# A change to a kernel

A Trainium2 kernel in Tile. Each change is traced through the code before it is run; then its result is given, and at the end why.

## The inputs

From the reference program:

~~~python
D_MODEL = 1024
BATCH = 1
SEQ = 2048
DEPTH = 2
GRID_W = 64
CHUNK = 128
Q_BLOCK = 128
D_A = D_MODEL // 2
H_A = 8
HD_A = D_A // H_A
D_B = D_MODEL // 2
HEAD_DIM = 64
H_B = D_B // HEAD_DIM
KV_HEADS = 2
Q_PER_KV = H_B // KV_HEADS
D_KV = KV_HEADS * HEAD_DIM
ROPE_AXIS_DIM = HEAD_DIM // 2
ROPE_THETA = 10000.0
EPS = 1e-6
SPLITS = (D_A, D_A, D_A, D_B, D_KV, D_KV, D_B)
D_IN = sum(SPLITS)
D_MIX = D_A + D_B
kernel_name = "hybrid_gmlp_axial_gqa_encoder"
_drawn_inputs = setup_inputs
def setup_inputs(seed: int = 0) -> dict:
    key = jax.random.key(seed)
    ks = jax.random.split(key, 12)
    f32 = jnp.float32
    x = jax.random.normal(ks[0], (BATCH, SEQ, D_MODEL), f32)
    w_in = jax.random.normal(ks[1], (DEPTH, D_MODEL, D_IN), f32) * D_MODEL ** -0.5
    w_out = jax.random.normal(ks[2], (DEPTH, D_MIX, D_MODEL), f32) * D_MIX ** -0.5
    pre_g = 1.0 + 0.05 * jax.random.normal(ks[3], (DEPTH, D_MODEL), f32)
    post_g = 1.0 + 0.05 * jax.random.normal(ks[4], (DEPTH, D_MODEL), f32)
    ln_a_g = 1.0 + 0.05 * jax.random.normal(ks[5], (DEPTH, D_A), f32)
    ln_a_b = 0.02 * jax.random.normal(ks[6], (DEPTH, D_A), f32)
    spatial_w = jax.random.normal(ks[7], (DEPTH, H_A, CHUNK, CHUNK), f32) * CHUNK ** -0.5
    spatial_b = 1.0 + 0.05 * jax.random.normal(ks[8], (DEPTH, H_A, CHUNK), f32)
    q_norm_g = 1.0 + 0.05 * jax.random.normal(ks[9], (DEPTH, HEAD_DIM), f32)
    k_norm_g = 1.0 + 0.05 * jax.random.normal(ks[10], (DEPTH, HEAD_DIM), f32)
    return {"x": x, "w_in": w_in, "w_out": w_out, "pre_g": pre_g, "post_g": post_g,
            "ln_a_g": ln_a_g, "ln_a_b": ln_a_b, "spatial_w": spatial_w, "spatial_b": spatial_b,
            "q_norm_g": q_norm_g, "k_norm_g": k_norm_g}
def setup_inputs(seed=0):
    import zlib
    import numpy as np
    out = dict(_drawn_inputs(seed))
    spreads = {}
    factors = {'ln_a_b': 3.579, 'q_norm_g': 8.0, 'k_norm_g': 8.0}
    for name, (base, spread) in spreads.items():
        noise = np.random.default_rng([zlib.crc32(name.encode()), seed]).standard_normal(out[name].shape)
        drawn = base * np.exp(spread * noise) if base else spread * noise
        out[name] = __import__('jax').numpy.asarray(drawn.astype(out[name].dtype))
    for name, factor in factors.items():
        out[name] = (out[name] * factor).astype(out[name].dtype)
    return out
~~~

## The kernel

This version passes the check below. Parts that the changes do not touch are left out, as marked.

~~~python
from contextlib import ExitStack
import concourse.bass as bass
import concourse.tile as tile
from concourse import bass_utils, mybir
from concourse.bass import ds, ts
from concourse.masks import make_identity
from concourse._compat import with_exitstack
F32 = mybir.dt.float32
F32R = mybir.dt.float32r
F16 = mybir.dt.float16
I32 = mybir.dt.int32
AF = mybir.ActivationFunctionType
ALU = mybir.AluOpType
AX = mybir.AxisListType
PSUM = bass.MemoryType.PSUM
DRAM = bass.MemoryType.DRAM
P = 128
D = 1024
ND = D // P
GRP = 512
TPG = GRP // P
NH = 8
HD = 64
NKV = 2
EPS = 1e-6
WB = 256
C_U, C_VA, C_GA, C_Q, C_K, C_GB = 0, 512, 1024, 1536, 2048, 2304
RSQRT_MAGIC = float(0x5F3759DF)
EXP_SHIFT = 4.1588830833596715
EXP_BITS = 0x7F800000
V_TOP = float(268 << 23)
NORM_SCALE = -8192.0 / D ** 0.5
@with_exitstack
def encoder(ctx: ExitStack, tc, x, w_in, w_out, pre_g, post_g, ln_a_g, ln_a_b,
            spatial_w, spatial_b, q_norm_g, k_norm_g, rope, out):
    nc = tc.nc
    S = x.shape[1]
    DEPTH = w_in.shape[0]
    NT = S // P
    NG = S // GRP
    HN = 2
    HALF = min(2, NG)
    const = ctx.enter_context(tc.tile_pool(name="const", bufs=1))
    big = ctx.enter_context(tc.tile_pool(name="big", bufs=6))
    wp = ctx.enter_context(tc.tile_pool(name="wp", bufs=6))
    fp = ctx.enter_context(tc.tile_pool(name="fp", bufs=10))
    rowp = ctx.enter_context(tc.tile_pool(name="rowp", bufs=5))
    lay = ctx.enter_context(tc.tile_pool(name="lay", bufs=1))
    small = ctx.enter_context(tc.tile_pool(name="small", bufs=2))
    psum = ctx.enter_context(tc.tile_pool(name="psum", bufs=1, space=PSUM))
    dram = ctx.enter_context(tc.tile_pool(name="dram", bufs=1, space=DRAM))
    def big_t(shape, name, dt=F32R):
        return big.tile(shape, dt, name=name, tag="big")
    def w_t(shape, name, dt=F32R):
        return wp.tile(shape, dt, name=name, tag="w")
    def f_t(name, n=GRP, dt=F32):
        return fp.tile([P, n], dt, name=name, tag="f")
    def row_t(name, shape=(P, D), dt=F32):
        return rowp.tile(list(shape), dt, name=name, tag="row")
    def ps_t(name):
        return psum.tile([P, GRP], F32, name=name, tag="ps", bufs=7)
    class Pinned:
        def __init__(self, engine):
            self.engine = engine
        def __getattr__(self, name):
            call = getattr(self.engine, name)
            def f(*args, **kw):
                return tc.keep_in_program_order(call(*args, **kw))
            return f
    PE, ACT, DVE, POOL = Pinned(nc.tensor), Pinned(nc.scalar), Pinned(nc.vector), Pinned(nc.gpsimd)
    ident = const.tile([P, P], F32, name="ident")
    make_identity(nc, ident)
    ones1 = const.tile([1, P], F32, name="ones1")
    nc.vector.memset(ones1, 1.0)
    two = const.tile([P, 32], F32, name="two")
# ... lines 76 to 79 left out
    one_h = const.tile([P, 32], F16, name="one_h")
    nc.vector.memset(one_h, 1.0)
    shift = const.tile([P, 1], F32, name="shift")
    nc.vector.memset(shift, EXP_SHIFT)
    ws_d = dram.tile([P, 2, NH * P], F32, name="ws_d")
    xn_d = [[dram.tile([P, D], F32, name=f"xn_{l}_{t}") for t in range(NT)] for l in range(DEPTH - 1)]
    q_d = [dram.tile([NH, 2, HD, GRP], F16, name=f"q_d{g}") for g in range(NG)]
    m_d = [dram.tile([NH, GRP], F16, name=f"m_d{g}") for g in range(NG)]
    gb_d = [dram.tile([P, TPG, NH * HD], F32, name=f"gb_d{g}") for g in range(NG)]
    y_d = [dram.tile([P, ND, 2, GRP], F32, name=f"y_d{g}") for g in range(NG)]
    h_d = [dram.tile([P, D], F32, name=f"h_d{t}") for t in range(HN * TPG)]
    a_d = [dram.tile([P, D], F32, name=f"a_d{j}") for j in range(TPG)]
    z_d = [dram.tile([P, 4, GRP], F32, name=f"z_d{g}") for g in range(NG)]
    def x_src(l, t):
        return x[0, t * P:(t + 1) * P, :] if l == 0 else xn_d[l - 1][t]
    def x_dst(l, t):
        return out[0, t * P:(t + 1) * P, :] if l == DEPTH - 1 else xn_d[l][t]
    def rsqrt_steps(ms, n, tag, v):
        y = small.tile([P, n], F32, name="rs_y", tag=f"rs_y{tag}")
        t = small.tile([P, n], F32, name="rs_t", tag=f"rs_t{tag}")
        steps = [lambda: v.tensor_scalar(y.bitcast(I32), ms.bitcast(I32), -0.5, RSQRT_MAGIC, ALU.mult, ALU.add)]
        for _ in range(3):
            steps += [lambda: v.tensor_tensor(t, y, y, ALU.mult),
                      lambda: v.scalar_tensor_tensor(t, t, -0.5, ms, ALU.mult, ALU.mult),
                      lambda: v.scalar_tensor_tensor(y, t, 1.5, y, ALU.add, ALU.mult)]
        return y, steps
    def rsqrt_row_steps(ss, z, tag, v):
        m = small.tile([P, 1], F32, name="rs_m", tag=f"rs_m{tag}")
        t = small.tile([P, 1], F32, name="rs_t", tag=f"rs_t{tag}")
        steps = [lambda: v.tensor_scalar(m, ss[:, 0:1], ss[:, 1:2], D * EPS, ALU.add, ALU.add),
                 lambda: v.tensor_scalar(z.bitcast(I32), m.bitcast(I32), -0.5, RSQRT_MAGIC, ALU.mult, ALU.add)]
        for c in (-3.0, -12.0, -768.0):
            steps += [lambda: v.tensor_scalar(t, z, z, m, ALU.mult, ALU.mult),
                      lambda c=c: v.tensor_scalar(z, t, c, z, ALU.add, ALU.mult)]
        return steps
    def rsqrt(ms, n, tag):
        y, steps = rsqrt_steps(ms, n, tag, nc.vector)
        for f in steps:
            f()
        return y
    class Obj:
        pass
    class Background:
        def __init__(self):
            self.now = 0
            self.jobs = []
        def add(self, delay, f):
            self.jobs.append((self.now + delay, f))
            self.jobs.sort(key=lambda j: j[0])
        def tick(self):
            self.now += 1
            for _ in range(2):
                if self.jobs and self.jobs[0][0] <= self.now:
                    self.jobs.pop(0)[1]()
        def flush(self):
            while self.jobs:
                self.jobs.pop(0)[1]()
    sums = psum.tile([P, GRP], F32, name="sums")
    bg = Background()
    PASSES = ((0, 0), (0, 1), (1, 0))
    class Project:
        def __init__(self, l):
            self.l = l
            self.stores = []
        def begin(self):
            self.g_pre = lay.tile([P, ND], F32, name="g_pre", bufs=2)
            raw = self.load_w([C_K])
            nc.sync.dma_start(self.g_pre, pre_g[self.l].rearrange("(t p) -> p t", p=P))
            self.w_kv = self.split_w(raw)
        def gains(self):
            l = self.l
            self.two = lay.tile([P, 32], F32, name="two_v")
            self.gain_q = lay.tile([P, 2, HD], F32, name="gain_q")
            self.gain_k = lay.tile([P, 2, HD], F32, name="gain_k")
# ... lines 154 to 159 left out
            top = small.tile([P, 2, 2], F32, name="g_top")
            e = small.tile([P, 2], F32, name="g_exp")
            inv = small.tile([P, 2], F32, name="g_inv")
            for i, gain in enumerate((self.gain_q, self.gain_k)):
                nc.vector.tensor_reduce(top[:, i, 0:1], gain[:, 0], AX.X, ALU.max)
                nc.vector.tensor_reduce(top[:, i, 1:2], gain[:, 0], AX.X, ALU.min, negate=True)
            nc.vector.tensor_tensor(e, top[:, :, 0], top[:, :, 1], ALU.max)
            ei = e.bitcast(I32)
            nc.vector.tensor_scalar(ei, ei, EXP_BITS, None, ALU.bitwise_and)
            nc.vector.tensor_scalar(ei, ei, float(97 << 23), float(157 << 23), ALU.max, ALU.min)
            nc.vector.tensor_scalar(inv.bitcast(I32), ei, -1.0, float(254 << 23), ALU.mult, ALU.add)
            for i, gain in enumerate((self.gain_q, self.gain_k)):
                nc.vector.tensor_scalar(gain, gain, inv[:, i:i + 1], None, ALU.mult)
            self.unit = lay.tile([P, 1], F32, name="unit", bufs=2)
            nc.vector.tensor_scalar(self.unit, e[:, 0:1], e[:, 1:2], HD ** -0.5, ALU.mult, ALU.mult)
        def spatial_weights(self):
            l = self.l
            self.lng = lay.tile([P, 4], F32, name="lng")
            nc.sync.dma_start(self.lng, ln_a_g[l].rearrange("(t p) -> p t", p=P))
            self.zbias = lay.tile([P, 4, P], F32, name="zbias")
            wsT = row_t("wsT")
            for hf in range(2):
                raw = f_t("fa")
                nc.sync.dma_start(raw.rearrange("p (g j) -> p g j", g=4),
                                  spatial_w[l, 4 * hf:4 * hf + 4].rearrange("g i j -> i g j"))
                hi = f_t("fh", dt=F32R)
                lo = f_t("fl", dt=F32R)
                def t(hf=hf, raw=raw, hi=hi, lo=lo):
                    ps = ps_t("pt")
                    for g in range(4):
                        PE.transpose(ps[:, g * P:(g + 1) * P], raw[:, g * P:(g + 1) * P], ident)
                    sl = slice(hf * GRP, (hf + 1) * GRP)
                    nc.vector.tensor_copy(wsT[:, sl], ps)
                    nc.scalar.copy(hi, wsT[:, sl])
                    nc.gpsimd.tensor_tensor(lo, wsT[:, sl], hi.bitcast(F32), ALU.subtract)
                    nc.sync.dma_start(ws_d[:, 0, sl], hi.bitcast(F32))
                    nc.sync.dma_start(ws_d[:, 1, sl], lo.bitcast(F32))
                bg.add(WS_DELAY + 2 * hf, t)
            lnb = f_t("fb")
            nc.sync.dma_start(lnb, ln_a_b[l].partition_broadcast(P))
            sb = row_t("sb_row", (1, D))
            nc.sync.dma_start(sb, spatial_b[l:l + 1].rearrange("o g i -> o (g i)"))
            for c in range(4):
                def b(c=c):
                    ps = ps_t("pt")
                    PE.matmul(ps[:, 0:2 * P], lnb[:, c * P:(c + 1) * P], wsT[:, 2 * c * P:(2 * c + 2) * P],
                              start=True, stop=False)
                    PE.matmul(ps[:, 0:2 * P], ones1, sb[:, 2 * c * P:(2 * c + 2) * P], start=False, stop=True)
                    nc.vector.tensor_copy(self.zbias[0:HD, c, :], ps[0:HD, 0:P])
                    nc.vector.tensor_copy(self.zbias[HD:P, c, :], ps[HD:P, P:2 * P])
                bg.add(WS_DELAY + 8 + 2 * c, b)
        def load_w(self, cols):
            raw = w_t([P, ND, WB], "w_raw", F32)
            n = WB // len(cols)
            for i, c in enumerate(cols):
                nc.sync.dma_start(raw[:, :, i * n:(i + 1) * n],
                                  w_in[self.l, :, c:c + n].rearrange("(d p) e -> p d e", p=P))
            return raw
        def split_w(self, raw):
            hi = w_t([P, ND, WB], "w_hi")
            lo = w_t([P, ND, WB], "w_lo")
            for d in range(ND):
                g = self.g_pre[:, d:d + 1]
                nc.scalar.activation(hi[:, d], raw[:, d], AF.Copy, scale=g)
                nc.vector.scalar_tensor_tensor(lo[:, d], raw[:, d], g, hi.bitcast(F32)[:, d],
                                               ALU.mult, ALU.subtract)
            return hi, lo
        def hT_jobs(self, g, tail=False):
            hT = [big_t([P, 2, ND // 2, GRP], "hT") for _ in range(2)]
            xs = [None] * TPG
            act, dve = (ACT, DVE) if tail else (nc.scalar, nc.vector)
            def prep(j):
                def f():
                    done = self.l > 0 and g < HN
                    src = h_d[g * TPG + j] if done else x_src(self.l, g * TPG + j)
                    if done:
                        xs[j] = xt = [f_t("x_h") for _ in range(2)]
                        for i in range(2):
                            nc.sync.dma_start(xt[i], src[:, i * GRP:(i + 1) * GRP])
                        return
                    row = row_t("x_t")
                    xs[j] = xt = [row[:, 0:GRP], row[:, GRP:D]]
                    nc.sync.dma_start(row, src)
                    junk = ps_t("sq")
                    parts = small.tile([P, 2], F32, name="ss_x", bufs=4)
                    for i in range(2):
                        nc.scalar.activation(junk, xt[i], AF.Square, accum_out=parts[:, i:i + 1])
                    z = small.tile([P, 1], F32, name="rs_x", bufs=4)
                    for f in rsqrt_row_steps(parts, z, "x", nc.vector):
                        f()
                    for i in range(2):
                        nc.vector.tensor_scalar(xt[i], xt[i], z, 1.0 / NORM_SCALE, ALU.mult, ALU.mult)
                return f
            def trans(j, q):
                def f():
                    ps = ps_t("pt").rearrange("p (d t) -> p d t", d=4)
                    for d in range(4):
                        PE.transpose(ps[:, d, :], xs[j][q][:, d * P:(d + 1) * P], ident)
                    sl = slice(j * P, (j + 1) * P)
                    act.copy(hT[q][:, 0, :, sl], ps)
                    dve.tensor_tensor(hT[q][:, 1, :, sl], ps, hT[q].bitcast(F32)[:, 0, :, sl], ALU.subtract)
                return f
            return hT, [prep(j) for j in range(TPG)], [trans(j, q) for j in range(TPG) for q in range(2)]
        def proj_tok(self, hT, j, w, ps=None, c0=0):
            if ps is None:
                ps = ps_t("pp")
            n = 0
            for a, b in PASSES:
                for d in range(ND):
                    PE.matmul(ps[:, c0:c0 + WB], hT[d // 4][:, a, d % 4, j * P:(j + 1) * P], w[b][:, d, :],
                              start=(n == 0), stop=(n == 3 * ND - 1))
                    n += 1
                bg.tick()
            return ps
        def proj_ch(self, hT, w, c0):
            ps = ps_t("pp")
            n = 0
            for a, b in PASSES:
                for d in range(ND):
                    PE.matmul(ps, w[b][:, d, c0:c0 + P], hT[d // 4][:, a, d % 4, :],
                              start=(n == 0), stop=(n == 3 * ND - 1))
                    n += 1
                    if n % 4 == 0:
                        bg.tick()
            return ps
        def rope_rows(self, g, gain):
            cs = f_t("fa").rearrange("p (t a d) -> p t a d", t=TPG, a=2)
            nc.sync.dma_start(cs.rearrange("p t a d -> p t (a d)"),
                              rope[g * GRP:(g + 1) * GRP, :].rearrange("(t p) e -> p t e", p=P))
            nc.gpsimd.tensor_tensor(cs, cs, gain.unsqueeze(1).broadcast_to([P, TPG, 2, HD]), ALU.mult)
            return cs
        def norm_rope(self, banks, n, tb):
            ms = small.tile([P, len(banks), 2, n], F32, name="ms_q", tag=f"ms_q{n}")
# ... lines 293 to 312 left out
        def banked(self, hT, w):
            banks = []
            for i in range(TPG // 2):
                ps = self.proj_tok(hT, 2 * i, w)
                banks.append(self.proj_tok(hT, 2 * i + 1, w, ps, WB))
            return banks
# ... lines 319 to 329 left out
                    def trans(t=g * TPG + 2 * i + j, j=j, kk=kk):
                        pk = ps_t("pt")
                        for k in range(NKV):
                            PE.transpose(pk[:, k * P:(k + 1) * P], kk[:, NKV * j + k], ident)
                        pk = pk[:, 0:NKV * P].rearrange("p (k s) -> p k s", k=NKV)
                        tt = slice(t * P, (t + 1) * P)
                        nc.scalar.copy(k_st[:, :, tt], pk)
                        nc.vector.tensor_tensor(k_lo[0:HD, :, tt], pk[0:HD], k_st[0:HD, :, tt], ALU.subtract)
# ... lines 338 to 357 left out
        def do_va(self, g, vs, ws):
            mv = small.tile([P, TPG, 2], F32, name="mv_v")
            ms = small.tile([P, TPG], F32, name="ms_v")
            for j, v in enumerate(vs):
                st = small.tile([P, 6], F32, name="st_v")
# ... lines 363 to 366 left out
            for j, vh in enumerate(vs):
                nc.vector.tensor_scalar(vh, vh, mv[:, j, 0:1], rs[:, j:j + 1], ALU.subtract, ALU.mult)
                s = Obj()
                def split(s=s, vh=vh):
                    s.hi = f_t("fh", dt=F32R)
                    s.lo = f_t("fl", dt=F32R)
                    nc.scalar.copy(s.hi, vh)
                    nc.gpsimd.tensor_tensor(s.lo, vh, s.hi.bitcast(F32), ALU.subtract)
                def mix(c, s=s, j=j):
                    if c == 0:
                        s.zt = f_t("fb").rearrange("p (c i) -> p c i", c=4)
                    pz = ps_t("pt")
                    cs, gs = slice(c * P, (c + 1) * P), slice(2 * c * P, (2 * c + 2) * P)
# ... lines 380 to 387 left out
                    if c == 3:
                        nc.sync.dma_start(z_d[g][:, :, j * P:(j + 1) * P], s.zt)
                bg.add(1 + 5 * j, split)
                for c in range(4):
                    bg.add(VA_DELAY + 5 * j + c, lambda c=c, mix=mix: mix(c))
        def do_gate(self, g, c, pg, pu):
            z = f_t("fb")
            nc.sync.dma_start(z, z_d[g][:, c, :])
            th = f_t("fa")
            nc.scalar.activation(th, pg, AF.Tanh, scale=0.5)
            nc.vector.scalar_tensor_tensor(th, th, 1.0, pg, ALU.add, ALU.mult)
            nc.vector.tensor_tensor(th, pu, th, ALU.mult)
            nc.vector.scalar_tensor_tensor(th, th, 0.5, z, ALU.mult, ALU.mult)
            hi = f_t("fh", dt=F32R)
            lo = f_t("fl", dt=F32R)
            nc.scalar.copy(hi, th)
            nc.gpsimd.tensor_tensor(lo, th, hi.bitcast(F32), ALU.subtract)
            nc.sync.dma_start(y_d[g][:, c, 0], hi.bitcast(F32))
            nc.sync.dma_start(y_d[g][:, c, 1], lo.bitcast(F32))
        def do_gb(self, g, banks, b):
            for i, ps in enumerate(banks):
                th = f_t("fa")
                nc.scalar.activation(th, ps, AF.Tanh, scale=0.5)
                nc.vector.scalar_tensor_tensor(th, th, 1.0, ps, ALU.add, ALU.mult)
                nc.sync.dma_start(gb_d[g][:, 2 * i:2 * i + 2, b * WB:(b + 1) * WB],
                                  th.rearrange("p (t e) -> p t e", t=2))
        def scale_v(self):
            v32, v16 = self.kv[2:]
            top = small.tile([P, 2], F32, name="v_top")
            row = small.tile([1, 1], F32, name="v_row")
            e = small.tile([P, 1], F32, name="v_exp")
            nc.vector.tensor_reduce(top[:, 0:1], v32.rearrange("p t k d -> p (t k d)"), AX.X, ALU.max)
            nc.vector.tensor_reduce(top[:, 1:2], v32.rearrange("p t k d -> p (t k d)"), AX.X, ALU.min, negate=True)
            nc.vector.tensor_tensor(top[:, 0:1], top[:, 0:1], top[:, 1:2], ALU.max)
            def spread():
                ps = ps_t("pt")
                PE.transpose(ps[0:1, 0:P], top[:, 0:1], ident)
                nc.vector.tensor_reduce(row, ps[0:1, 0:P], AX.X, ALU.max)
            def spread_row():
                self.top = ps_t("pt")
                PE.matmul(self.top[:, 0:1], ones1, row, start=True, stop=True)
            def scale():
                nc.vector.tensor_copy(e, self.top[:, 0:1])
                ei = e.bitcast(I32)
                nc.vector.tensor_scalar(ei, ei, EXP_BITS, None, ALU.bitwise_and)
                nc.vector.tensor_scalar(ei, ei, float(64 << 23), None, ALU.max)
                nc.vector.tensor_scalar(ei, ei, -1.0, V_TOP, ALU.mult, ALU.add)
                nc.vector.tensor_scalar(self.two, two, e, None, ALU.mult)
            def apply(i):
                def f():
                    t = slice(4 * i, 4 * i + 4)
                    hi = v16[:, t, :, 0:HD]
                    nc.scalar.activation(hi, v32[:, t], AF.Copy, scale=e)
                    nc.vector.scalar_tensor_tensor(v16[:, t, :, HD:2 * HD], v32[:, t], e, hi, ALU.mult, ALU.subtract)
                return f
            bg.add(6, spread)
            bg.add(11, spread_row)
            bg.add(13, scale)
            for i in range(NT // 4):
                bg.add(14 + i, apply(i))
        def run(self, kv, first, last_jobs, first_wo):
            self.kv = kv
            hTs = {0: first}
            halves = [list(range(h, min(h + HALF, NG))) for h in range(0, NG, HALF)]
            w_kv = self.w_kv
            for n, gs in enumerate(halves):
                if len(gs) > 1:
                    hTs[gs[1]], preps, trans = self.hT_jobs(gs[1])
                    late = self.l == 0 and n == 0
                    for j, f in enumerate(preps):
                        if late:
                            bg.add(8 + j, f)
                        else:
                            f()
                    for m, f in enumerate(trans):
                        bg.add((13 if late else T_DELAY) + 3 * m // 2, f)
                if n == 0:
                    self.gains()
                w = self.split_w(self.load_w([C_Q]))
                for i, g in enumerate(gs):
                    if i == 0:
                        for f in self.stores:
                            f()
                        self.stores = []
                    if i == len(gs) - 1:
                        raw = self.load_w([C_Q + WB])
                    self.do_kv(g, self.banked(hTs[g], w_kv))
                    if i == len(gs) - 1:
                        w_next = self.split_w(raw)
                        raw = self.load_w([C_VA])
# ... lines 478 to 486 left out
                raw = self.load_w([C_VA + WB])
                ws = [row_t("ws", dt=F32R) for _ in range(2)]
                for i in range(2):
                    nc.sync.dma_start(ws[i].bitcast(F32), ws_d[:, i])
                w = [w, self.split_w(raw)]
                raw = self.load_w([C_GB])
                for g in gs:
                    vs = []
                    for j in range(TPG):
                        ps = self.proj_tok(hTs[g], j, w[0])
                        self.proj_tok(hTs[g], j, w[1], ps, WB)
                        v = f_t("fv")
                        nc.scalar.copy(v, ps)
                        vs.append(v)
                    self.do_va(g, vs, ws)
                w = self.split_w(raw)
                blocks = [[C_GB + WB]] + [[C_GA + c * P, C_U + c * P] for c in range(4)]
                if n + 1 < len(halves):
                    blocks.append([C_K])
                if n + 1 == len(halves):
                    self.scale_v()
                    last_jobs()
# ... lines 509 to 515 left out
                for c in range(4):
                    raw = self.load_w(blocks.pop(0)) if blocks else None
                    for i, g in enumerate(gs):
                        if i == len(gs) - 1 and c == 3 and n + 1 < len(halves):
                            g2 = halves[n + 1][0]
                            hTs[g2], preps, trans = self.hT_jobs(g2)
                            for j in range(TPG):
                                preps[j]()
                            for m, f in enumerate(trans):
                                bg.add(6 + 2 * m, f)
                        pg = self.proj_ch(hTs[g], w, 0)
                        pu = self.proj_ch(hTs[g], w, P)
                        self.do_gate(g, c, pg, pu)
                        if i == 0 and c == 3 and n + 1 == len(halves):
                            hTs[g] = None
                            first_wo()
                        if i == 0 and raw is not None:
                            w_next = self.split_w(raw)
                    w = w_next
                w_kv = w
                bg.flush()
    KK_DELAY = 20
    Q_DELAY = 16
    PRE = 8
    SHARE_0 = 15
    SHARE = 15
    T_DELAY = 9
    VA_DELAY = 9
    LAG = 3
    LAG_LO = 3
    BATCH = 8
    N_HI = 12
    N_F = 4
    N_LO = 12
    LAST_0 = 5
    LAST_1 = 12
    WS_DELAY = 18
    def attend(l, kv, nxt):
        k_st, k_lo, _, v16 = kv
        wo = [[], []]
        g_post = None
        def wout_steps(cs, act, dve):
            for b in range(2):
                wo[b].append(big_t([P, ND // 2, D], "wo"))
            def step(c, hf):
                def f():
                    if hf == 0:
                        step.raw = row_t("wo_raw")
                        nc.sync.dma_start(step.raw, w_out[l, c * P:(c + 1) * P, :])
                    sl = slice(hf * GRP, (hf + 1) * GRP)
                    hi = wo[0][c // 4][:, c % 4, sl]
                    act.copy(hi, step.raw[:, sl])
                    dve.tensor_tensor(wo[1][c // 4][:, c % 4, sl], step.raw[:, sl], hi.bitcast(F32), ALU.subtract)
                return f
            return [step(c, hf) for c in cs for hf in range(2)]
        units = [(qb, h) for qb in range(NG) for h in range(NH)]
        later = {}
        def at(k, f):
            later.setdefault(k, []).append(f)
        state = [Obj() for _ in units]
        pairs = [Obj() for _ in range(len(units) // 2)]
        def load_qm(u):
            qb, h = units[u]
            s = state[u]
            s.qm = f_t("q_m", dt=F16)
            nc.sync.dma_start(s.qm, q_d[qb][h].rearrange("a d t -> (a d) t"))
            s.mx = small.tile([P, TPG, NG], F32, name="mx", bufs=3)
        def load_q(u):
            qb, h = units[u]
            s = state[u]
            s.qs = f_t("q_st", dt=F16)
            nc.sync.dma_start(s.qs, q_d[qb][h].rearrange("a d t -> (a d) t"))
            s.q2 = f_t("q2", dt=F16)
            nc.sync.dma_start(s.q2[0:HD], q_d[qb][h, 0])
            nc.sync.dma_start(s.q2[HD:HD + 1], m_d[qb][h:h + 1])
        def max_step(u, n, pe, dve):
            s = state[u]
            j, c = n // NG, n % NG
            kv = units[u][1] // (NH // NKV)
            ps = ps_t("pmax")
            pe.matmul(ps, s.qm[:, j * P:(j + 1) * P], k_st[:, kv, c * GRP:(c + 1) * GRP], start=True, stop=True)
            dve.tensor_reduce(s.mx[:, j, c:c + 1], ps, AX.X, ALU.max)
        def max_row(u, dve):
            s = state[u]
            s.m = small.tile([P, TPG], F32, name="m_neg", bufs=3)
            dve.tensor_reduce(s.m, s.mx, AX.X, ALU.max, negate=True)
        def stack_max(u, pe, act):
            s = state[u]
            qb, h = units[u]
            ps = ps_t("t2")
            pe.transpose(ps[0:TPG, 0:P], s.m, ident)
            rows = small.tile([TPG, P], F16, name="m_rows")
            act.copy(rows, ps[0:TPG, 0:P])
            nc.sync.dma_start(m_d[qb][h].rearrange("(t p) -> t p", p=P), rows)
        def finish(u, k):
            qb, h = units[u]
            side = h % 2
            s, pr = state[u], pairs[u // 2]
            r, o = slice(side * HD, (side + 1) * HD), slice((1 - side) * HD, (2 - side) * HD)
            def half():
                if side == 0:
                    pr.o = f_t("o_pair")
                ACT.copy(pr.o[r], s.po[o])
            def whole():
                DVE.tensor_tensor(pr.o[r], s.po[r], pr.o[r], ALU.add)
            def den_t():
                s.ds = f_t("den")
                DVE.transpose(s.ds, sums)
            def den():
                s.pd = ps_t("pd")
                rows = s.ds.rearrange("p (t c j) -> p t c j", c=4, j=32)
                for c in range(4):
                    PE.matmul(s.pd[32 * c:32 * c + 32, 0:TPG], layers[l].two, rows[:, :, c, 0], start=True, stop=True)
            def rden():
                s.rd = small.tile([P, TPG], F32, name="rden")
                DVE.reciprocal(s.rd, s.pd[:, 0:TPG])
            def gate():
                gv = pr.gb[:, :, r]
                DVE.tensor_tensor(gv, gv, s.rd.unsqueeze(2).broadcast_to([P, TPG, HD]), ALU.mult)
            def gate_t():
                pr.pg = ps_t("pg")
                for j in range(TPG):
                    PE.transpose(pr.pg[:, j * P:(j + 1) * P], pr.gb[:, j, :], ident)
            def mul():
                DVE.tensor_tensor(pr.o, pr.pg, pr.o, ALU.mult)
            def split():
                y_hi = f_t("y_hi", dt=F32R)
                y_lo = f_t("y_lo", dt=F32R)
                ACT.copy(y_hi, pr.o)
                (DVE if u + 1 == len(units) else POOL).tensor_tensor(y_lo, pr.o, y_hi.bitcast(F32), ALU.subtract)
                if (qb, h) == units[-1]:
                    last_y.extend([y_hi, y_lo])
                    return
                c = 4 + h // 2
                nc.sync.dma_start(y_d[qb][:, c, 0], y_hi.bitcast(F32))
                nc.sync.dma_start(y_d[qb][:, c, 1], y_lo.bitcast(F32))
            if u + 1 == len(units):
                for n, f in ((0, den_t), (0, den), (1, rden), (1, gate), (1, half), (1, whole), (2, gate_t), (2, mul),
                             (2, split)):
                    at(k + n, f)
                return
            at(k, half)
            at(k, whole)
            at(k, den_t)
            narrow.append(den)
            at(k + BATCH, rden)
            at(k + BATCH + 1, gate)
            if side == 0:
                return
            at(k + BATCH + 3, gate_t)
            at(k + BATCH + 4, mul)
            at(k + BATCH + 5, split)
        narrow = []
        post_queue = []
        last_y = []
        def part_steps():
            seq = []
            for j in range(TPG):
                s = Obj()
                def load(s=s, j=j):
                    s.y = w_t([P, ND, 2, P], "y_t")
                    nc.sync.dma_start(s.y.bitcast(F32)[:, 0:4], y_d[NG - 1][:, 0:4, :, j * P:(j + 1) * P])
                    s.o = row_t("o_t")
                def mm(n, c, a, b, hf, s=s):
                    def f():
                        if n == 0:
                            s.ps = ps_t("pout")
                        PE.matmul(s.ps, s.y[:, c, a, :], wo[b][0][:, c, hf * GRP:(hf + 1) * GRP],
                                  start=(n == 0), stop=(n == 11))
                    return f
                def evac(hf, s=s, j=j):
                    def f():
                        ACT.copy(s.o[:, hf * GRP:(hf + 1) * GRP], s.ps)
                        if hf == 1:
                            nc.sync.dma_start(a_d[j], s.o)
                    return f
# ... lines 692 to 695 left out
                seq.append((load, body))
            order = [seq[0][0]] + [lambda: None] * 12
            for j in range(TPG):
                if j + 1 < TPG:
# ... lines 700 to 702 left out
        def product(s, lhs, c, b, hf, start, stop):
            PE.matmul(s.ps[hf], lhs, wo[b][c // 4][:, c % 4, hf * GRP:(hf + 1) * GRP], start=start, stop=stop)
        def out_steps(qb):
            loads, bodies = [], []
            for j in range(TPG):
                t = qb * TPG + j
                s = Obj()
                s.ps = [None, None]
                def load(s=s, j=j):
                    s.y = w_t([P, ND, 2, P], "y_t")
                    for cs in (slice(0, 4), slice(4, ND)):
                        nc.sync.dma_start(s.y.bitcast(F32)[:, cs], y_d[qb][:, cs, :, j * P:(j + 1) * P])
                def begin(s=s, t=t):
                    s.x = row_t("x_r")
                    nc.sync.dma_start(s.x, x_src(l, t))
                    s.o = row_t("o_t")
                    s.ss = small.tile([P, 2], F32, name="ss_o", bufs=4)
                def mm(n, c, a, b, s, hf):
                    def f():
                        if n == 0:
                            s.ps[hf] = ps_t("pout")
                        product(s, s.y[:, c, a, :], c, b, hf, n == 0, n == 3 * ND - 1)
                    return f
                def evac(s, hf, t):
                    def f():
                        sl = slice(hf * GRP, (hf + 1) * GRP)
                        ACT.activation(s.o[:, sl], s.ps[hf], AF.Square, accum_out=s.ss[:, hf:hf + 1])
                        DVE.tensor_tensor(s.o[:, sl], s.ps[hf], g_post[:, sl], ALU.mult)
                        if hf == 1:
                            post_queue.extend(post_steps(s, t))
                    return f
                body = [begin]
                for hf in range(2):
                    mms = [(c, a, b) for c in range(ND) for a, b in PASSES]
                    body += [mm(n, *m, s, hf) for n, m in enumerate(mms)] + [evac(s, hf, t)]
                loads.append(load)
                bodies.append(body)
            seq = [loads[0], loads[1]]
            for j, body in enumerate(bodies):
                seq += body
                if j + 2 < TPG:
                    seq.append(loads[j + 2])
            return seq
        def last_steps():
            qb = NG - 1
            held = TPG // 2
            tiles = [Obj() for _ in range(TPG)]
            def load_y(i):
                def f():
                    y = w_t([P, ND, 2, P], "y_t").rearrange("p c a t -> p (c a t)")[:, 0:3 * 4 * P]
                    y = y.rearrange("p (c a t) -> p c a t", c=3, a=2)
                    nc.sync.dma_start(y.bitcast(F32), y_d[qb][:, 4:ND - 1, :, i * 2 * P:(i + 1) * 2 * P])
                    for k in range(2):
                        s = tiles[2 * i + k]
                        s.y = y[:, :, :, k * P:(k + 1) * P]
                        s.ps = [None, None]
                return f
            def load_part(i):
                def f():
                    while post_queue:
                        post_queue.pop(0)()
                    for j in (2 * i, 2 * i + 1):
                        tiles[j].o = row_t("o_t")
                        nc.sync.dma_start(tiles[j].o, a_d[j])
                        tiles[j].ss = small.tile([P, 2], F32, name="ss_o", bufs=4)
                return f
            def load_x(i):
                def f():
                    x = w_t([P, 2, D], "x_w", F32)
                    for k in range(2):
                        tiles[2 * i + k].x = x[:, k]
                        nc.sync.dma_start(x[:, k], x_src(l, qb * TPG + 2 * i + k))
                return f
            def mm(s, hf, n, c, a, b, stop):
                def f():
                    if n == 0:
                        s.ps[hf] = ps_t("pout")
                    product(s, s.y[:, c - 4, a, :], c, b, hf, n == 0, stop)
                return f
            def rest(s, j, hf):
                def f():
                    if j >= held:
                        s.ps[hf] = ps_t("pout")
                    for n, (a, b) in enumerate(PASSES):
                        product(s, last_y[a][:, j * P:(j + 1) * P], ND - 1, b, hf, n == 0 and j >= held, n == 2)
                return f
            def add(s, hf):
                def f():
                    o = s.o[:, hf * GRP:(hf + 1) * GRP]
                    DVE.tensor_tensor(o, s.ps[hf], o, ALU.add)
                return f
            def square(s, hf):
                def f():
                    ACT.activation(s.ps[hf], s.o[:, hf * GRP:(hf + 1) * GRP], AF.Square,
                                   accum_out=s.ss[:, hf:hf + 1])
                return f
            def post(i):
                def f():
                    both = [post_steps(tiles[j], qb * TPG + j, last=True) for j in (2 * i, 2 * i + 1)]
                    for pair in zip(*both):
                        post_queue.extend(pair)
                return f
            seq = []
            for j, s in enumerate(tiles):
                for hf in range(2):
                    mms = [(c, a, b) for c in range(4, ND - 1) for a, b in PASSES]
                    seq += [mm(s, hf, n, *m, j >= held and n == 8) for n, m in enumerate(mms)]
                    if j >= held:
                        seq.append(add(s, hf))
# ... lines 812 to 821 left out
        def post_steps(s, t, last=False):
            z = small.tile([P, 1], F32, name="rs_o", bufs=4)
            def gain(i):
                sl = slice(i * WB, (i + 1) * WB)
                return lambda: POOL.tensor_tensor(s.o[:, sl], s.o[:, sl], g_post[:, sl], ALU.mult)
            def add(hf):
                def f():
                    sl = slice(hf * GRP, (hf + 1) * GRP)
                    DVE.scalar_tensor_tensor(s.o[:, sl], s.o[:, sl], z, s.x[:, sl], ALU.mult, ALU.add)
                    if last and nxt is None:
                        nc.sync.dma_start(x_dst(l, t)[:, sl], s.o[:, sl])
                return f
            steps = ([gain(i) for i in range(D // WB)] if last else []) + rsqrt_row_steps(s.ss, z, "o", DVE) + [add(0), add(1)]
            def store():
                nc.sync.dma_start(x_dst(l, t), s.o)
# ... lines 837 to 840 left out
            if nxt is not None and t < HN * TPG:
                ss = small.tile([P, 2], F32, name="ss_o", bufs=4)
                zh = small.tile([P, 1], F32, name="rs_o", bufs=4)
                def square(hf):
                    sl = slice(hf * GRP, (hf + 1) * GRP)
                    return lambda: ACT.activation(s.x[:, sl], s.o[:, sl], AF.Square, accum_out=ss[:, hf:hf + 1])
                def scale(hf):
                    sl = slice(hf * GRP, (hf + 1) * GRP)
                    return lambda: DVE.tensor_scalar(s.x[:, sl], s.o[:, sl], zh, 1.0 / NORM_SCALE,
                                                     ALU.mult, ALU.mult)
                steps += [square(0), square(1)] + rsqrt_row_steps(ss, zh, "o", DVE) + [scale(0), scale(1)]
                steps.append(lambda: nc.sync.dma_start(h_d[t], s.x))
            return steps
        total = len(units) * NT
        fill = []
        fill_to = NH * NT
        pre = min(PRE, len(units) - 2)
        steps = TPG * NG
        span = ((len(units) - 1) * NT - 16) // (len(units) - pre)
        def before():
            n0 = 0
            for u in range(pre):
                bg.add(max(n0 - 10, 0), lambda u=u: load_qm(u))
                for n in range(steps):
                    bg.add(n0 + 4 + n, lambda u=u, n=n: max_step(u, n, PE, nc.vector))
                bg.add(n0 + steps + 6, lambda u=u: max_row(u, nc.vector))
                bg.add(n0 + steps + 8, lambda u=u: stack_max(u, PE, nc.scalar))
                n0 += steps
            bg.add(n0 + 4, lambda: load_q(0))
            bg.add(n0 + 4, lambda: load_qm(pre))
        def first_wo():
            nonlocal g_post
            g_post = row_t("g_post")
            nc.sync.dma_start(g_post, post_g[l].partition_broadcast(P))
            nc.scalar.mul(g_post, g_post, 1.0 / NORM_SCALE)
            for f in wout_steps(range(4), nc.scalar, nc.vector):
                f()
        yield before, first_wo
        both = [w_t([P, 8, GRP], "p_parts", F16) for _ in range(3)]
        both = [b[:, n] for b in both for n in range(8)]
        his, los = both[:N_HI], both[N_HI:]
        fs = w_t([P, N_F, GRP], "p_f", F32)
        def p_hi(k):
            return his[k % N_HI]
        def p_f(k):
            return fs[:, k % N_F]
        def p_lo(k):
            return los[k % N_LO]
        for n, f in enumerate(wout_steps(range(4, ND), ACT, DVE)):
            at(12 + 12 * n, f)
        at(1, lambda: fill.extend(part_steps()))
        for u in range(1, len(units)):
            at(u * NT - 10, lambda u=u: load_q(u))
        for u in range(pre, len(units)):
            k0 = (u - pre) * span
            if k0 >= 8:
                at(k0 - 8, lambda u=u: load_qm(u))
            for n in range(steps):
                at(k0 + n * span // steps, lambda u=u, n=n: max_step(u, n, PE, DVE))
            at(k0 + span + 1, lambda u=u: max_row(u, DVE))
            at(k0 + span + 3, lambda u=u: stack_max(u, PE, ACT))
        def load_gb(u):
            qb, h = units[u]
            pairs[u // 2].gb = f_t("gb").rearrange("p (t e) -> p t e", t=TPG)
            nc.sync.dma_start(pairs[u // 2].gb, gb_d[qb][:, :, (h // 2) * P:(h // 2 + 1) * P])
        def pop_fill(n):
            for _ in range(n):
                if fill and fill[0] is None:
                    if not last_y:
                        return
                    fill.pop(0)
                if fill:
                    fill.pop(0)()
        def weight(k):
            return 2 if k >= total - 2 * NT else 1
        end = total + LAG_LO
        def sub_lo(k, engine):
            engine.tensor_tensor(p_lo(k), p_f(k), p_hi(k), ALU.subtract)
        def dve_share(k):
            n = SHARE_0 if k < NH * NT else SHARE
            return k * n // 100 != (k + 1) * n // 100
        def begin_last():
            nonlocal fill_to
            assert not fill
            fill.extend(last)
            fill_to = end + LAST_1
        load, last = last_steps()
        if nxt is not None:
            at(end + 3, nxt.begin)
        at(total - LAST_0 - 7, load)
        at(total - LAST_0, begin_last)
        for k in range(end + 4):
            if k < total:
                u, i = k // NT, k % NT
                s = state[u]
                kv = units[u][1] // (NH // NKV)
                if i == 0 and units[u][1] % 2 == 0:
                    load_gb(u)
                ss = slice(i * P, (i + 1) * P)
                sp = ps_t("sp")
                PE.matmul(sp, k_st[:, kv, ss], s.qs, start=True, stop=False)
                PE.matmul(sp, k_lo[0:HD + 1, kv, ss], s.q2[0:HD + 1], start=False, stop=True)
                ACT.activation(p_hi(k), sp, AF.Exp, bias=shift, scale=layers[l].unit)
                ACT.activation(p_f(k), sp, AF.Exp, bias=shift, scale=layers[l].unit)
                if not dve_share(k):
                    sub_lo(k, POOL)
            for _ in range(2):
                if post_queue:
                    post_queue.pop(0)()
            kb = k - 1
            if 0 <= kb < total and dve_share(kb):
                sub_lo(kb, DVE)
            for f in later.pop(k, []):
                f()
            if k >= end:
                pop_fill((4, 5, 20)[min(k - end, 2)])
            elif fill:
                room = sum(weight(q) for q in range(k, max(k + 1, fill_to)))
                pop_fill(-(-len(fill) * weight(k) // room))
            kb = k - LAG
            if 0 <= kb < total:
                u, i = kb // NT, kb % NT
                s = state[u]
                kv = units[u][1] // (NH // NKV)
                if i == 0:
                    s.po = ps_t("po")
                PE.matmul(s.po, v16[:, i, kv, :], p_hi(kb), start=(i == 0), stop=False)
            kb = k - LAG_LO
            if 0 <= kb < total:
                u, i = kb // NT, kb % NT
                s = state[u]
                kv = units[u][1] // (NH // NKV)
                if i % BATCH == BATCH - 1:
                    while narrow:
                        narrow.pop(0)()
                    for n in range(i - BATCH + 1, i + 1):
                        kn = kb - i + n
                        q = n % 2 * HD
                        for c in range(0, HD, 32):
                            PE.matmul(s.po[q + c:q + c + 32], v16[:, n, kv, c:c + 32], p_lo(kn),
                                      start=False, stop=(n >= NT - 2))
                        q = HD - q
                        PE.matmul(sums[q:q + 32], one_h, p_lo(kn), start=(n < 2), stop=(n >= NT - 2))
                        PE.matmul(sums[q + 32:q + HD], one_h, p_hi(kn), start=(n < 2), stop=(n >= NT - 2))
                if i == NT - 1:
                    finish(u, k + 1)
                    if units[u][1] == NH - 1 and u + 1 < len(units):
                        fill_to = min(k + 16 + NH * NT, total - LAST_0)
                        at(k + 16, lambda qb=units[u][0]: fill.extend(out_steps(qb)))
        assert not later
        if nxt is not None:
            nxt.first, preps, trans = nxt.hT_jobs(0, True)
            for j in range(TPG):
                bg.add(1 + j, preps[j])
                bg.add(6 + 4 * j, trans[2 * j])
                bg.add(8 + 4 * j, trans[2 * j + 1])
        n = 0
        while fill:
            pop_fill(1)
            n += 1
            if n % 2 == 0:
                bg.tick()
            for _ in range(2):
                if post_queue:
                    post_queue.pop(0)()
        bg.flush()
        while post_queue:
            post_queue.pop(0)()
    layers = [Project(l) for l in range(DEPTH)]
    layers[0].first, preps, trans = layers[0].hT_jobs(0)
    for j in range(TPG):
        preps[j]()
        if j == 0:
# ... lines 1014 to 1019 left out
    for l in range(DEPTH):
        k_t = big_t([P, 2, NKV, S], "k_t", F16)
        kv = [k_t[:, 0], k_t[:, 1]]
        v_t = big_t([P, 2, NT * NKV * HD], "v_st")
        kv.append(v_t.bitcast(F32)[:, 0].rearrange("p (t k d) -> p t k d", t=NT, k=NKV))
        kv.append(v_t.bitcast(F16)[:, 1].rearrange("p (t k d) -> p t k d", t=NT, k=NKV))
        nc.vector.memset(kv[1][HD:HD + 1], 1.0)
        att = attend(l, kv, layers[l + 1] if l + 1 < DEPTH else None)
        layers[l].run(kv, layers[l].first, *next(att))
        for _ in att:
            pass
_INS = ['x', 'w_in', 'w_out', 'pre_g', 'post_g', 'ln_a_g', 'ln_a_b', 'spatial_w', 'spatial_b',
        'q_norm_g', 'k_norm_g']
def _rope_table(seq):
    import numpy as np
    pos = np.arange(seq)
    inv = (np.float32(10000.0) ** (-np.arange(0, 32, 2, dtype=np.float32) / np.float32(32))).astype(np.float32)
    parts = []
    for p in (pos // 64, pos % 64):
        ang = p.astype(np.float32)[:, None] * inv[None, :]
        parts.append((np.cos(ang), np.sin(ang)))
    c = np.concatenate([parts[0][0], parts[0][0], parts[1][0], parts[1][0]], axis=1)
    s = np.concatenate([-parts[0][1], parts[0][1], -parts[1][1], parts[1][1]], axis=1)
    return np.ascontiguousarray(np.concatenate([c, s], axis=1).astype(np.float32))
def kernel(**inputs):
# ... lines 1045 to 1054 left out
    for name, a in given:
        arrays[f"in_{name}_dram"] = a
        args.append(nc.dram_tensor(f"in_{name}_dram", a.shape, _mybir.dt.from_np(a.dtype), kind="ExternalInput").ap())
    args.append(nc.dram_tensor("out_0_dram", shape, _mybir.dt.float32, kind="ExternalOutput").ap())
# ... lines 1059 to 1063 left out
~~~

## The check

Each version is built for the chip and then run in the instruction-level simulator with its race detector on. The run must end, and the outputs must be finite and agree with the reference within bounds. A version can fail by a data race, a semaphore race, a deadlock, NaN or inf, wrong values, a read of memory that it has not written, or a refusal by the build. The simulator fills memory that was never written with NaN and refuses most reads of bytes that still belong to an earlier tile. Tile gives a tile its slot at its first write; tiles of one tag take their slots in the order in which the code first writes them, while other ready work may be reordered; a deadlock over slots is found when the kernel is built.

## Change 1, to the kernel above

~~~diff
--- before.py
+++ after.py
@@ -42,7 +42,7 @@
     HALF = min(2, NG)
     const = ctx.enter_context(tc.tile_pool(name="const", bufs=1))
     big = ctx.enter_context(tc.tile_pool(name="big", bufs=6))
-    wp = ctx.enter_context(tc.tile_pool(name="wp", bufs=6))
+    wp = ctx.enter_context(tc.tile_pool(name="wp", bufs=8))
     fp = ctx.enter_context(tc.tile_pool(name="fp", bufs=10))
     rowp = ctx.enter_context(tc.tile_pool(name="rowp", bufs=5))
     lay = ctx.enter_context(tc.tile_pool(name="lay", bufs=1))
@@ -543,10 +543,10 @@
     VA_DELAY = 9
     LAG = 3
     LAG_LO = 3
-    BATCH = 8
-    N_HI = 12
+    BATCH = 16
+    N_HI = 20
     N_F = 4
-    N_LO = 12
+    N_LO = 20
     LAST_0 = 5
     LAST_1 = 12
     WS_DELAY = 18
@@ -876,7 +876,7 @@
             for f in wout_steps(range(4), nc.scalar, nc.vector):
                 f()
         yield before, first_wo
-        both = [w_t([P, 8, GRP], "p_parts", F16) for _ in range(3)]
+        both = [w_t([P, 8, GRP], "p_parts", F16) for _ in range((N_HI + N_LO) // 8)]
         both = [b[:, n] for b in both for n in range(8)]
         his, los = both[:N_HI], both[N_HI:]
         fs = w_t([P, N_F, GRP], "p_f", F32)
~~~

### Trace

1. Hunks:
   - `wp` goes from 6 to 8 slots of tag "w", 8 KiB each.
   - `BATCH` 8→16, `N_HI` and `N_LO` 12→20. These touch the `p_hi`/`p_lo` rings, the group of low-part matmuls into `s.po` and `sums`, the popping of `narrow`, and the `at(k + BATCH...)` times in `finish`.
   - `both` takes (20+20)/8 = 5 tiles instead of 3, so 40 slices of [P, 512] F16.

2. Does the space fit? In bytes per partition: big 6·16384 = 98304, wp 8·8192 = 65536, fp 10·2048 = 20480, rowp 5·4096 = 20480, in all 204800. The Trainium skill's SBUF page gives about 208 KiB usable, which leaves about 8,000. Printed const tiles take about 1248, lay about 3360, small about 2900, together about 7500. It fits narrowly. Parts of `norm_rope` and `gains` are left out, so the exact total stays open, with no refusal shown.

3. Does tag "w" suffice? Five `p_parts` plus `fs` hold 6 of 8, leaving 2 for `y_t`. Before it was 3+1 of 6, also leaving 2. Closed by `bufs=8`.

4. Are ring entries overwritten early? The group runs at kb = 15, k = 18, and reads kn = 0..15 while entries to 18 are written: 19 live of 20. Middle: kb = 31, k = 34, entries 16..34, again 19. Last: kb = 511, k = 514, entries 496..511. `his = both[:20]`, `los` has 20. Closed.

5. PSUM flags: `s.po` opens at i = 0 over the whole bank, and low parts add with `start=False`. In `sums`, n = 0 opens quadrants 64 and 96, n = 1 opens 0 and 32. `den_t` of the previous unit runs 15 iterations before the next group. Closed.

6. `den` against `rden`: with a group at k = K, `finish(u, K+1)` appends `den`, and the next group pops it at K+16. `rden` comes at K+17, `gate` K+18, `gate_t` K+20, `mul` K+21, `split` K+22. The order inside the unit holds. For unit 30, K = 498: `rden` 515, `gate` 516, before unit 31's `gate_t` at 517. Closed.

7. Does anything else assume `split` was earlier? `at(k + 16, ... fill.extend(out_steps(qb)))` fires at K+16. For unit 7, kb = 127, K = 130: out_steps at 146, `split` at 152. Four bodies of 51 steps plus 4 loads give 208 steps over room 274−146 = 128, so `pop_fill` takes 2 at once: `loads[0]` and `loads[1]`. They read `y_d[0][:, 4:8]`, but c = 7 is written only at 152. In layer 0 those bytes were never written. Formerly `split` came at 144. This is a real fault when the kernel runs.

8. Do the 10 "f" slots hold, with lifetimes longer by 8? span = (31·16−16)/24 = 20. At k = 152, before `split` of unit 7, the live tiles are:
   - `gb` of pair 4 (loaded 128) and `pr.o` of pair 3, still to be read by `split`;
   - `pr.o` of pair 4 and `s.ds` of unit 8 (both from 147), `ds` held until `den` at 162;
   - `qs`, `q2` of unit 9 (last read at 159) and of unit 10 (loaded 150);
   - `qm` of unit 15 (last max step at 140+18 = 158), and `qm` of unit 16, loaded at 160−8 = 152 and registered ahead of `split`.

   That is 10. `y_hi` is the eleventh, `y_lo` the twelfth.

9. Can a slot come free first? `ACT.copy(y_hi, pr.o)` is pinned in program order, so the Exps of 153 onward wait behind it. The earliest release is `qm` 15 at PE's step of 158. PE, also pinned, must first take `sp` for 153..158, six banks that only those Exps free. The open `po` of unit 9 is the seventh of `bufs=7`, and the max step's `pmax` would be the eighth, without counting `pout`. PE stops before that read, and its p_hi products for kb ≥ 153 need the same Exps. The release of `pr.o` pair 3 needs `y_lo`, later still. The cycle is closed: `y_hi` slot ← PE at 158 ← ACT Exps ← `y_hi`.

10. Same place with BATCH 8: `split` at 144 sees `gb`, one `pr.o`, `qs`/`q2` of unit 9, one `qm`: 5 plus 2, at most 7. `s.ds` had gone at 138 and `pr.o` of pair 4 did not exist. The pressure thus comes from the change.

11. Last tile: printed `load_y` reads c = 4..6, with `load` at 500. Unit 29 now splits at 504 instead of 496, a likely second early read; the line that returns `load` is left out.

12. Weighing: the slot cycle is met when the kernel is built, before any simulated read. The unwritten read of `y_d[0][:, 7]` would follow if the build got through. The space total is close but shows no overflow. The forecast is a deadlock over the "f" slots, with the unwritten read ranked second.

Verdict before the run: it deadlocks (chance of passing: 3 in 100).

### Result

The version deadlocked.

~~~text
DeadlockException: Deadlock detected!
Tile y_t_9858 (needed by I-9859, InstDMACopy from kernel.py::714) is waiting for a slot of tag 'w' of pool 'wp' (bufs=8); all of that tag's slots are held by p_f_7042, p_parts_7037, p_parts_7038, p_parts_7039, p_parts_7040, p_parts_7041, y_t_9349, y_t_9352.
Tile y_hi_9519 (needed by I-9521, InstTensorCopy from kernel.py::68) is waiting for a slot of tag 'f' of pool 'fp' (bufs=10); all of that tag's slots are held by den_9440, gb_9079, o_pair_8926, o_pair_9437, q2_9226, q2_9480, q_m_9203, q_m_9516, q_st_9224, q_st_9478.
Tile pmax_9567 (needed by I-9568, InstMatmult from kernel.py::68) is waiting for a slot of tag 'ps' of pool 'psum' (bufs=7); all of that tag's slots are held by pmax_9555, po_9448, pout_9446, sp_9528, sp_9539, sp_9549, sp_9561.
If the tiles on a line above must be live at the same time, raise bufs= for their tag or give some of them another tag.
  line 1059, in kernel: with _tile.TileContext(nc) as tc:
~~~

## Trying a fix

Steps 8 and 9 name this cycle: `y_hi_9519` lacks an "f" slot, ten being held, and `pmax_9567` lacks one of seven "ps" slots. Step 7 holds too. The repair here restores the eight-step epilogue delay without shrinking the 16-entry group; more slots would hardly fit.

~~~diff
--- before.py
+++ after.py
@@ -658,13 +658,12 @@
             at(k, whole)
             at(k, den_t)
-            narrow.append(den)
-            at(k + BATCH, rden)
-            at(k + BATCH + 1, gate)
+            at(k + 7, den)
+            at(k + 8, rden)
+            at(k + 9, gate)
             if side == 0:
                 return
-            at(k + BATCH + 3, gate_t)
-            at(k + BATCH + 4, mul)
-            at(k + BATCH + 5, split)
-        narrow = []
+            at(k + 11, gate_t)
+            at(k + 12, mul)
+            at(k + 13, split)
         post_queue = []
         last_y = []
@@ -972,6 +971,4 @@
                 kv = units[u][1] // (NH // NKV)
                 if i % BATCH == BATCH - 1:
-                    while narrow:
-                        narrow.pop(0)()
                     for n in range(i - BATCH + 1, i + 1):
                         kn = kb - i + n
~~~

For a group at K, `den` runs at K+8, `rden` at K+9 and `split` at K+14. Unit 7 splits at 144, before `out_steps` at 146; unit 29 splits at 496, before `load` at 500. The "f" lifetimes return to the passing version's. Moving `den` ahead of the step's filler is a small ordering risk. A fault hidden by the deadlock is possible, but the 20-entry rings close. Chance of passing: 85 in 100.

The patched version passed the check.

The patched version passed in the simulator, without a run on a chip. This confirms that the build and step 2's space hold with 16-entry groups and 20-entry rings. The patch cures the fault by separating the delay in `finish` from `BATCH`. It gives up placing `den` beside the narrow matmuls of the next group. Restoring `split` to K+14 also closes step 7's early read, which no run showed.

## Why change 1 failed

The rule is Tile's: a slot is given at first write, and pinned work keeps its order, so a pinned write that waits for a slot also holds back the later work of its engine. Here that work feeds the reads that would free one. Before the change `BATCH` was 8, so `split` came before the next pair's `o_pair` and the later prefetches were written, and slots were left for `y_hi` and `y_lo`.

On a chip. The build stops while the instructions are being ordered, so no program exists and nothing reaches a chip.

The trace in hindsight. The forecast was right, and steps 8 and 9 decided it. Step 9 is incomplete: its six `sp` banks are what reaching 158 would need, while the message shows four `sp`, one `po`, one `pout` and two `pmax` counting the one that waits, so PE likely stops at the max step of 156. DVE likely waits for an Exp at `sub_lo(kb, DVE)` for kb = 153, which leaves `pmax_9555` unreduced. The message's line on `y_t_9858` likely only follows from this: the two earlier `y_t` tiles are freed by `out_steps` products on PE, which is stopped. The patched version, with the same pools, fits. Step 7's early read was never run; in the patched version unit 7 splits at 144, before `out_steps` at 146. Step 11 leans on a left-out line; unit 29 now splits at 496, before 500.

To carry over. When a batch size also sets the delay of later steps, list every tile of the shared tag live at the delayed first write, including the next units' prefetches, and check whether the pinned engine that waits for the slot also feeds the reads that would free one. Then compare the delayed stores with any reader scheduled at a fixed offset, such as `at(k + 16, ...)`.
